# A change to a kernel

A Trainium2 kernel in raw Bass. Each change is traced through the code before it is run; then its result is given, and at the end why.

## The inputs

From the reference program:

~~~python
D_MODEL = 1024
BATCH = 1
SEQ = 2048
DEPTH = 1
DEC_BATCH = 8
DEC_SEQ = 16
PAST_LEN = 512
CHUNK = 64
QBLOCK = 128
N_HEADS = 8
QK_NOPE = 64
QK_ROPE = 32
V_DIM = 64
Q_LORA = 256
KV_LORA = 256
ROPE_THETA = 10000.0
MLA_WIDTH = N_HEADS * V_DIM
ATTN_SCALE = 1.0 / math.sqrt(QK_NOPE + QK_ROPE)
POOL_WINDOWS = (2, 4, 8, 16)
N_POOL_GROUPS = 4
POOL_WIDTH = D_MODEL - MLA_WIDTH
POOL_GROUP_W = POOL_WIDTH // N_POOL_GROUPS
POOL_HIST = max(POOL_WINDOWS) - 1
IN_WIDTH = Q_LORA + KV_LORA + QK_ROPE + POOL_WIDTH
D_FF = 2816
CONV_W = 3
PLE_DIM = 256
ALPHA = (2 * DEPTH) ** 0.25
BETA = (8 * DEPTH) ** -0.25
LN_EPS = 1e-5
RMS_EPS = 1e-6
NEG = -1e30
kernel_name = "mla_pool_convffn_deepnorm_stream_step"
_drawn_inputs = setup_inputs
def setup_inputs(seed: int = 0) -> dict:
    key = jax.random.key(seed)
    ks = jax.random.split(key, 32)
    f32 = jnp.float32
    nrm = lambda k, shape, std: jax.random.normal(k, shape, f32) * std
    return {
        "x_prompt": nrm(ks[0], (BATCH, SEQ, D_MODEL), 1.0),
        "x_sample": nrm(ks[1], (DEC_BATCH, DEC_SEQ, D_MODEL), 1.0),
        "cache_ckv": nrm(ks[2], (DEPTH, DEC_BATCH, PAST_LEN, KV_LORA), 1.0),
        "cache_krope": nrm(ks[3], (DEPTH, DEC_BATCH, PAST_LEN, QK_ROPE), 1.0),
        "state_pool": nrm(ks[4], (DEPTH, DEC_BATCH, POOL_HIST, POOL_WIDTH), 1.0),
        "state_ffn_conv": nrm(ks[5], (DEPTH, DEC_BATCH, CONV_W - 1, 2 * D_FF), 1.0),
        "p_prompt": nrm(ks[6], (DEPTH, BATCH, SEQ, PLE_DIM), 1.0),
        "p_sample": nrm(ks[7], (DEPTH, DEC_BATCH, DEC_SEQ, PLE_DIM), 1.0),
        "w_in": nrm(ks[8], (DEPTH, D_MODEL, IN_WIDTH), D_MODEL ** -0.5),
        "g_q": 1.0 + nrm(ks[9], (DEPTH, Q_LORA), 0.02),
        "w_q_b": nrm(ks[10], (DEPTH, Q_LORA, N_HEADS * (QK_NOPE + QK_ROPE)), Q_LORA ** -0.5),
        "g_kv": 1.0 + nrm(ks[11], (DEPTH, KV_LORA), 0.02),
        "w_kv_b": nrm(ks[12], (DEPTH, KV_LORA, N_HEADS * (QK_NOPE + V_DIM)), KV_LORA ** -0.5),
        "w_pool": nrm(ks[13], (DEPTH, N_POOL_GROUPS, POOL_GROUP_W, POOL_GROUP_W), POOL_GROUP_W ** -0.5),
        "s_pool": 1.0 + nrm(ks[14], (DEPTH, POOL_WIDTH), 0.02),
        "w_o": nrm(ks[15], (DEPTH, D_MODEL, D_MODEL), BETA * D_MODEL ** -0.5),
        "ln1_g": 1.0 + nrm(ks[16], (DEPTH, D_MODEL), 0.02),
        "ln1_b": nrm(ks[17], (DEPTH, D_MODEL), 0.02),
        "w_up": nrm(ks[18], (DEPTH, D_MODEL, 2 * D_FF), D_MODEL ** -0.5),
        "w_dw": nrm(ks[19], (DEPTH, CONV_W, 2 * D_FF), CONV_W ** -0.5),
        "b_dw": nrm(ks[20], (DEPTH, 2 * D_FF), 0.02),
        "w_down": nrm(ks[21], (DEPTH, D_FF, D_MODEL), BETA * D_FF ** -0.5),
        "w_pg": nrm(ks[22], (DEPTH, D_MODEL, D_MODEL), D_MODEL ** -0.5),
        "w_pe": nrm(ks[23], (DEPTH, PLE_DIM, D_MODEL), BETA * PLE_DIM ** -0.5),
        "ln2_g": 1.0 + nrm(ks[24], (DEPTH, D_MODEL), 0.02),
        "ln2_b": nrm(ks[25], (DEPTH, D_MODEL), 0.02),
    }
def setup_inputs(seed=0):
    import zlib
    import numpy as np
    out = dict(_drawn_inputs(seed))
    spreads = {}
    factors = {'cache_krope': 4.322,
     'g_q': 8.0,
     'g_kv': 2.817,
     's_pool': 8.0,
     'ln1_g': 2.822,
     'ln1_b': 2.811,
     'b_dw': 7.138,
     'ln2_g': 2.847,
     'ln2_b': 2.806}
    for name, (base, spread) in spreads.items():
        noise = np.random.default_rng([zlib.crc32(name.encode()), seed]).standard_normal(out[name].shape)
        drawn = base * np.exp(spread * noise) if base else spread * noise
        out[name] = __import__('jax').numpy.asarray(drawn.astype(out[name].dtype))
    for name, factor in factors.items():
        out[name] = (out[name] * factor).astype(out[name].dtype)
    return out
~~~

## The kernel

This version passes the check below. Parts that the changes do not touch are left out, as marked.

~~~python
from contextlib import ExitStack
import concourse.bass as bass
from concourse import mybir
F32 = mybir.dt.float32
F32R = mybir.dt.float32r
ACT = mybir.ActivationFunctionType
ALU = mybir.AluOpType
AX = mybir.AxisListType
P = 128
D = 1024
KD = D // P
SEQ = 2048
# ... lines 13 to 24 left out
FT = FF // P
# ... lines 26 to 1600 left out
AHEAD_W = ("A11", "A12", "S2", "S1", "S3", "S4", "A22")
AHEAD_SUMS = ("S3", "S1", "S2", "S4")
AHEAD_HIGHS = ("A11", "A12", "A22", "S3", "S1", "S2", "B11", "B21", "S4")
AHEAD_POOL = ("S3", "S1", "S2")
def mix(nc, g, pre, hand, odd, x_in_ffn):
    with ExitStack() as ctx:
# ... lines 1607 to 1642 left out
        ahead_raw = {"A11": idle_m[0][:, H[0]], "A12": idle_m[0][:, H[1]], "S1": idle_m[1][:, H[0]],
                     "A22": idle_m[1][:, H[1]], "S3": x_raw[:, 1, H[0]], "S2": x_raw[:, 1, H[1]],
                     "S4": x_raw[:, 0, H[0]]}
# ... lines 1646 to 1741 left out
        def _(pool):
# ... lines 1743 to 1797 left out
            pool.tensor_tensor(a["S3"], a["A11"], a["S1"], ALU.subtract).then_inc(ahead_sum, 1)
# ... lines 1799 to 1807 left out
            pool.tensor_tensor(a["S4"], a["A12"], a["S2"], ALU.subtract).then_inc(ahead_sum, 1)
# ... lines 1809 to 1873 left out
        def _(dve):
# ... lines 1875 to 1939 left out
            for name in ("A11", "A12", "A22", "B11", "B21", "S4"):
# ... lines 1941 to 1963 left out
                if first:
                    wait_piece(pe, KD + 1)
                pe.wait_ge(split_lo, at(t, 2, 1))
                pe.wait_ge(prod, at(t - 1, 2, 1))
                for k in range(2):
                    for i in range(2):
                        mm = product(pe, ps_e[i][:, :], (e_hi[:, u, k, :], e_lo[:, u, k, :]),
                                     (W_E[k][0][:, H[i]], W_E[k][1][:, H[i]]), k == 0, k == 1)
                mm.then_inc(emb, 1)
            def turn(t, u):
                pe.wait_ge(shifted, at(t, 1, 0))
                for i in range(2):
                    pe.wait_ge(tlo, at(t - 1, 2, i))
                    for k in range(4):
                        mm = pe.transpose(ps_t[i][:, k * P:(k + 1) * P],
                                          work[:, u, (4 * i + k) * P:(4 * i + k + 1) * P], ident[:, :])
                    mm.then_inc(turned, 1)
            def gates(t, first=False):
                pe.wait_ge(sig, at(t - 1, 2, 1))
                for k in range(KD):
                    if first:
                        wait_piece(pe, KD + 2 + k)
                    if k % 4 == 0:
                        pe.wait_ge(tlo, at(t, 2, k // 4))
                    for i in range(2):
                        mm = product(pe, ps_g[i][:, :], (t_hi[:, k, :], t_lo[:, k, :]),
                                     (W_G[k][0][:, H[i]], W_G[k][1][:, H[i]]), k == 0, k == KD - 1)
                mm.then_inc(gated, 1)
            def step(t, u):
                mix(t + 1, parts=range(0, KD - 2))
                turn(t, u)
                mix(t + 1, parts=range(KD - 2, KD))
                embed(t, u)
                gates(t)
            mix(1)
            pe.wait_ge(const_in, 48)
            turn(0, 0)
            embed(0, 0, True)
            gates(0, True)
            with pe.Fori(0, 7) as it:
                step(2 * it + 1, 1)
                step(2 * it + 2, 0)
            step(TT - 2, 1)
            embed(TT - 1, 0)
            turn(TT - 1, 0)
            gates(TT - 1)
            for _ in range(MIX_WARM):
                pe.matmul(ps_m[0][:, :], t_hi[:, 0, :], W_G[0][0][:, H[0]], start=True, stop=True, skip_group_check=True)
def phase_mix(nc, g):
    pass
BLOCKS = (6, 6, 5)
FIRST = (0, 6, 12)
BW = BLOCKS[0] * P
HALF_K = KD // 2
HALVES = [n * P // 2 for n in BLOCKS]
PRODUCTS = 7
A11, A12, S2, S1, S3, S4, A22 = range(PRODUCTS)
B11, B21, T2, T1, T3, B22, T4 = range(PRODUCTS)
HT = P // 2
TILE_X = HALF_K * HT
XW = BLOCKS[0] * TILE_X
PAIRS_F = FT // 2
LAST = PAIRS_F - 1
MIX_WARM = 28
def phase_ffn(nc, g):
    pass
def flat(t):
    return t.rearrange("p a b -> p (a b)")
def weight_slot(w_first, hand, j):
    if j < 6:
        cols = slice(CW * (j % 2), CW * (j % 2 + 1))
        return tuple(t[:, cols] for t in w_first[j // 2])
    return tuple(flat(t)[:, 2 * XW:2 * XW + CW] for t in (hand.hi, hand.lo))
def token_slot(hand, odd, j):
    if j in (B11, B21):
        return tuple(flat(t)[:, j * XW:(j + 1) * XW] for t in (hand.hi, hand.lo))
    at0 = (0 if j == T2 else 2) * XW
    return flat(odd)[:, at0:at0 + XW], flat(odd)[:, at0 + XW:at0 + 2 * XW]
def operand_rows(g, b, j):
    name, c, width = {B11: ("q_t", 0, 3), B21: ("q_t", 1, 3), B22: ("q_t", 2, 3),
# ... lines 2044 to 2050 stand in the diff
def ffn(nc, g, hand, w_first, odd, x_in):
    assert sum(BLOCKS) == TT
    with ExitStack() as ctx:
        ar = Arena(nc, ctx, "ff")
        sb, bank, sem = ar.sb, ar.bank, ar.sem
        w = [weight_slot(w_first, hand, j) for j in range(PRODUCTS)]
        w_raw = sb("w_raw", [P, PRODUCTS + 1, CW])
        x_own = sb("x_own", [P, 6, XW], F32R)
        x_sets = [token_slot(hand, odd, j) for j in (B11, B21, T2, T1)] \
            + [(x_own[:, 2 * n, :], x_own[:, 2 * n + 1, :]) for n in range(3)]
        d_own = sb("d_own", [P, 2, CW], F32R)
        last_odd = odd[:, 3, :]
        d_pieces = [(last_odd[:, 0:CW], last_odd[:, CW:2 * CW]), (last_odd[:, 2 * CW:3 * CW], last_odd[:, 3 * CW:4 * CW]),
                    (d_own[:, 0, :], d_own[:, 1, :]),
                    tuple(flat(t)[:, 2 * XW + CW:2 * XW + 2 * CW] for t in (hand.hi, hand.lo))]
        d_raw = sb("d_raw", [P, CW])
        h_hi, h_lo = sb("h_hi", [P, 2, BW], F32R), sb("h_lo", [P, 2, BW], F32R)
        cv = [sb("cv_a", [P, BW]), sb("cv_b", [P, BW])]
        hist = sb("hist", [P, PAIRS_F, 4, 2 * ROWS])
        y_early = hand.raw.rearrange("p a b -> p (a b)").rearrange("p (t d) -> p t d", d=D)
        y_own = sb("y", [P, BLOCKS[0] - 4, D])
        y = [y_early[:, t, :] if t < 4 else y_own[:, t - 4, :] for t in range(BLOCKS[0])]
        up = [sb("up_a", [P, 2 + BW]), sb("up_b", [P, 2 + BW])]
        carry = sb("carry", [P, 2, FT, 2])
        taps = sb("taps", [P, 2, FT, 4])
        ln_g, ln_b = sb("ln_g", [P, D]), sb("ln_b", [P, D])
        stats, mv = sb("stats", [P, BLOCKS[0], 12]), sb("mv", [P, BLOCKS[0], 2])
        var_eps, rstd, power = sb("var_eps", [P, BLOCKS[0]]), sb("rstd", [P, BLOCKS[0]]), sb("power", [P, 1])
        neg_mean, offset = sb("neg_mean", [P, BLOCKS[0]]), sb("offset", [P, BLOCKS[0]])
        ps_x = [bank("u0"), bank("u1")]
        ps_y, ps_z = bank("uy"), bank("uz")
        ps_d = [bank(f"d{i}") for i in range(4)]
        const_in, ln_in, hist_in, met = sem("const_in"), sem("ln_in"), sem("hist_in"), sem("met")
        raw_in = {j: sem(f"raw_in{j}") for j in (A11, A12, S1)}
        raw_in22 = [sem("raw_in22_0"), sem("raw_in22_1")]
        d_in = sem("d_in")
        y_in, st_y, st_c = sem("y_in"), sem("st_y"), sem("st_c")
        combined, whi = sem("combined"), sem("whi")
        wlo_dve, wlo_pool = sem("wlo_dve"), sem("wlo_pool")
        dhi, dlo = sem("dhi"), sem("dlo")
        xhi, xlo_dve, xlo_pool = sem("xhi"), sem("xlo_dve"), sem("xlo_pool")
        prod, copied, joined = sem("prod"), sem("copied"), sem("joined")
        begun, conv = sem("begun"), sem("conv")
        carried = sem("carried")
        silu, mul = sem("silu"), sem("mul")
        hhi, hlo = sem("hhi"), sem("hlo")
        down, added = sem("down"), sem("added")
        stat, aggr, eps = sem("stat"), sem("aggr"), sem("eps")
        rs, offs = sem("rs"), sem("offs")
        centred, scaled, shifted = sem("centred"), sem("scaled"), sem("shifted")
        cleared, powered = sem("cleared"), sem("powered")
        H = (slice(0, 512), slice(512, 1024))
        def per_f(b, f, per, k):
            return (b * FT + f + 2) * per + k + 1
        def per_pair(b, p, per, k):
            return (FIRST[b] * PAIRS_F + BLOCKS[0] + p * BLOCKS[b]) * per + k + 1
        def before_pair(b, p):
            if isinstance(p, int) and p == 0:
                return per_pair(b - 1, LAST, 1, BLOCKS[b - 1] - 1) if b else BLOCKS[0]
            return per_pair(b, p - 1, 1, BLOCKS[b] - 1)
        def split_n(b, f, j):
            return (b * FT + f + 1) * PRODUCTS + j + 1
        def done_n(b, f):
            return b * FT + f + 2
        def sum_n(b, f, k):
            return (b * FT + f + 2) * 4 + k + 1
        def low_done(b, f, j):
            done, roles = (wlo_pool, POOL_W) if j in POOL_W else (wlo_dve, DVE_W)
            return done, (b * FT + f + 1) * len(roles) + roles.index(j) + 1
        def down_n(b, p, m):
            return (b * PAIRS_F + p + 1) * 4 + m + 1
        def following(b, f, by):
            if isinstance(f, int) and f + by >= FT:
                return b + 1, f + by - FT
            return b, f + by
        def prompt_w(b):
            return BLOCKS[b] * P - (SAMPLE if b == 2 else 0)
        def sample_rows(buf):
            at0 = 2 + prompt_w(2)
            return buf[:, at0:at0 + ROWS * (NEW + 2)].rearrange("p (r t) -> p r t", t=NEW + 2)
# ... lines 2131 to 2269 left out
        def _(pool):
            pool.sem_inc(combined, 3 * 4)
            pool.sem_inc(dlo, 4)
            if POOL_W:
                pool.sem_inc(wlo_pool, 2 * len(POOL_W))
            pool.memset(power[:, :], -0.5).then_inc(powered, 1)
            pool.wait_ge(powered, 1)
            def weight_low(b, f, pb, pf, j):
                if j in POOL_W and not (b == 0 and isinstance(f, int) and f == 1):
                    pool.wait_ge(whi, split_n(pb, pf, j))
                    pool.tensor_tensor(w[j][1], w_raw[:, j, :], f32(w[j][0]), ALU.subtract).then_inc(wlo_pool, 1)
            def combine(b, f, pf, par, ops=range(4)):
                pb, pf_ = following(b, f, -1)
                a11, a12, s1, a22 = w_raw[:, A11, :], w_raw[:, A12, :], w_raw[:, S1, :], raw22(par)
                s2, s3, s4 = w_raw[:, S2, :], w_raw[:, S3, :], w_raw[:, S4, :]
                if 0 in ops:
                    pool.wait_ge(combined, sum_n(pb, pf_, 3))
                    pool.wait_ge(raw_in[A11], 16 * (b * FT + f + 1))
                    pool.wait_ge(raw_in[S1], 16 * (b * FT + f + 1))
                    weight_low(b, f, pb, pf_, S3)
                    pool.wait_ge(*low_done(pb, pf_, S3))
                    pool.tensor_tensor(s3, a11, s1, ALU.subtract).then_inc(combined, 1)
                    pool.wait_ge(combined, sum_n(b, f, 0))
                    pool.wait_ge(raw_in22[par], 16 * (b * PAIRS_F + pf + 1))
                    pool.tensor_tensor(s1, s1, a22, ALU.add).then_inc(combined, 1)
                    pool.wait_ge(combined, sum_n(b, f, 1))
                    pool.tensor_tensor(s2, s1, a11, ALU.subtract).then_inc(combined, 1)
                if 3 in ops:
                    pool.wait_ge(combined, sum_n(b, f, 2))
                    pool.wait_ge(raw_in[A12], 16 * (b * FT + f + 1))
                    weight_low(b, f, pb, pf_, S4)
                    pool.wait_ge(*low_done(pb, pf_, S4))
                    pool.tensor_tensor(s4, a12, s2, ALU.subtract).then_inc(combined, 1)
            def down_lows(b, p, parts):
                for m in parts:
                    pool.wait_ge(dhi, down_n(b, p, m))
                    hi, lo = down_piece(b, p, m)
                    pool.tensor_tensor(lo, d_raw[:, :], f32(hi), ALU.subtract).then_inc(dlo, 1)
            def tokens(b, roles):
                w_ = BLOCKS[b] * TILE_X
                for j in roles:
                    hi, lo = (t[:, 0:w_] for t in x_sets[j])
                    pool.wait_ge(xhi, PRODUCTS * b + j + 1)
                    pool.tensor_tensor(lo, f32(lo), f32(hi), ALU.subtract).then_inc(xlo_pool, 1)
            def offsets(b, tiles):
                pool.wait_ge(ln_in, 32)
                for t in tiles:
                    n = FIRST[b] + t + 1
                    pool.wait_ge(eps, n)
                    pool.tensor_tensor(rstd[:, t:t + 1], var_eps[:, t:t + 1], power[:, :], ALU.pow).then_inc(rs, 1)
                    pool.wait_ge(rs, n)
                    pool.tensor_tensor(offset[:, t:t + 1], neg_mean[:, t:t + 1], rstd[:, t:t + 1], ALU.mult)\
                        .then_inc(offs, 1)
            def scale(b, tiles):
                for t in tiles:
                    pool.wait_ge(centred, FIRST[b] + t + 1)
                    pool.tensor_tensor(y[t], y[t], ln_g[:, :], ALU.mult).then_inc(scaled, 1)
            tokens(0, POOL_X[0:1])
            combine(0, 1, 0, 1)
            tokens(0, POOL_X[1:])
            for b in range(3):
                if b > 0:
                    tokens(b, POOL_X)
                if b > 0:
                    offsets(b - 1, range(BLOCKS[b - 1]))
                    scale(b - 1, range(0, 2))
                combine(b, 2, 1, 0, (0, 1, 2))
                down_lows(b, 0, (0,))
                combine(b, 2, 1, 0, (3,))
                if b > 0:
                    scale(b - 1, range(2, 4))
                down_lows(b, 0, (1, 2))
                if b > 0:
                    scale(b - 1, range(4, BLOCKS[b - 1]))
                down_lows(b, 0, (3,))
                with pool.Fori(0, LAST - 1) as q:
                    combine(b, 2 * q + 3, q + 1, 1)
                    combine(b, 2 * q + 4, q + 2, 0, (0, 1, 2))
                    down_lows(b, q + 1, (0,))
                    combine(b, 2 * q + 4, q + 2, 0, (3,))
                    down_lows(b, q + 1, (1, 2, 3))
                combine(b, FT - 1, LAST, 1)
                if b < 2:
                    combine(b + 1, 0, 0, 0, (0, 1, 2))
                down_lows(b, LAST, (0,))
                if b < 2:
                    combine(b + 1, 0, 0, 0, (3,))
                down_lows(b, LAST, (1, 2, 3))
                if b < 2:
                    combine(b + 1, 1, 0, 1)
            for t in range(BLOCKS[2]):
                offsets(2, (t,))
                if t > 0:
                    scale(2, (t - 1,))
            scale(2, (BLOCKS[2] - 1,))
        @block.scalar
        def _(act):
            for s, n in ((copied, 4), (carried, 2)):
                act.sem_inc(s, 2 * n)
            act.sem_inc(whi, 2 * PRODUCTS)
            act.sem_inc(dhi, 4)
            act.sem_inc(xhi, 2)
            def weights(b, f, roles, pf=None, par=None):
                for j in roles:
                    raw = w_raw[:, j, :]
                    if j == A22:
                        act.wait_ge(raw_in22[par], 16 * (b * PAIRS_F + pf + 1))
                        raw = raw22(par)
                    elif j in (A11, A12):
                        act.wait_ge(raw_in[j], 16 * (b * FT + f + 1))
                    else:
                        act.wait_ge(combined, sum_n(b, f, {S3: 0, S1: 1, S2: 2, S4: 3}[j]))
                    nb, nf = following(b, f, -1)
                    act.wait_ge(prod, per_f(nb, nf, PRODUCTS, j))
                    act.activation(w[j][0], raw, ACT.Copy).then_inc(whi, 1)
            def down_highs(b, p, parts):
                for m in parts:
                    act.wait_ge(d_in, 16 * (down_n(b, p, m) - 4))
                    if at_end(b, p):
                        act.wait_ge(prod, per_f(2, FT - 1, PRODUCTS, A12 if m < 2 else S2))
                    else:
                        act.wait_ge(down, before_pair(b, p))
                    act.activation(down_piece(b, p, m)[0], d_raw[:, :], ACT.Copy).then_inc(dhi, 1)
            def tokens(b, roles):
                w_ = BLOCKS[b] * TILE_X
                for j in roles:
                    act.wait_ge(x_in[j], 16 * (b + 1))
                    hi, lo = (t[:, 0:w_] for t in x_sets[j])
                    act.activation(hi, f32(lo), ACT.Copy).then_inc(xhi, 1)
            def copy(b, f, par, k):
                s, right, j = ((0, 0, A11), (0, 1, S2), (1, 1, S3), (1, 0, A22))[k]
                pb, pf = following(b, f, -1)
                act.wait_ge(conv, per_f(pb, pf, 4, 1 if s == 0 else 3))
                act.wait_ge(prod, per_f(b, f, PRODUCTS, j))
                for dst, src in halves_of(b, s, right, ps_x[par]):
                    op = act.activation(dst, src, ACT.Copy)
                op.then_inc(copied, 1)
            def carry_in(b, f, p, i, s):
                pb, pf = following(b, f, -1)
                at_f = slice(f, f + 1) if isinstance(f, int) else ds(f, 1)
                act.wait_ge(conv, per_f(pb, pf, 4, 1 if s == 0 else 3))
                act.wait_ge(carried, per_f(pb, pf, 2, s))
                act.activation(up[s][:, 0:2], carry[:, s, at_f, :], ACT.Copy)
                if b == 2:
                    act.wait_ge(hist_in, 64)
                    act.activation(sample_rows(up[s])[:, :, 0:2], history_rows(p, i, s), ACT.Copy)
            def carry_out(b, f, p, i, s):
                pw = prompt_w(b)
                at_f = slice(f, f + 1) if isinstance(f, int) else ds(f, 1)
                if b == 2:
                    act.activation(history_rows(p, i, s), sample_rows(up[s])[:, :, NEW:NEW + 2], ACT.Copy)
                act.activation(carry[:, s, at_f, :], up[s][:, pw:pw + 2], ACT.Copy).then_inc(carried, 1)
            def begin(b, f, p, i, s):
                pw = prompt_w(b)
                at_f = slice(f, f + 1) if isinstance(f, int) else ds(f, 1)
                out = cv[s]
                act.wait_ge(joined, per_f(b, f, 4, 3))
                if s == 1:
                    act.wait_ge(copied, per_f(b, f, 4, 3))
                nb, nf = following(b, f, -1)
                if s == 0:
                    act.wait_ge(hlo, done_n(nb, nf))
                else:
                    act.wait_ge(mul, done_n(nb, nf))
                scale, bias = taps[:, s, at_f, 2:3], taps[:, s, at_f, 3:4]
                op = act.activation(out[:, 0:pw], up[s][:, 2:2 + pw], ACT.Identity, scale=scale, bias=bias)
                if b == 2:
# ... lines 2437 to 2461 left out
            def period(b, f, p, i, before, x_next=False, centring=None):
# ... lines 2463 to 2496 left out
                if more:
                    weights(nb, nf, (S3,))
# ... lines 2499 to 2502 left out
                if more:
                    weights(nb, nf, (S4,))
# ... lines 2505 to 2522 left out
        def _(dve):
# ... lines 2524 to 2531 left out
            def weights(b, f, roles, par=None):
                for j in roles:
                    if j in POOL_W:
# ... lines 2535 to 2544 left out
            def join(b, f, par, k):
                s, right, bank, j, c = ((0, 0, ps_z, A12, 0), (0, 1, ps_y, S1, 1), (1, 1, ps_y, S3, 2),
                                        (0, 1, ps_z, S4, 2))[k]
# ... lines 2548 to 2598 left out
            def period(b, f, par, before, adds=None, x_next=False, after_last=False, shifts=((), (), (), ())):
# ... lines 2600 to 2637 left out
                if more:
                    weights(nb, nf, (S3,))
# ... lines 2640 to 2647 left out
                if more:
                    weights(nb, nf, (S4,))
# ... lines 2650 to 2678 left out
        def _(pe):
            pe.sem_inc(prod, 2 * PRODUCTS)
            pe.sem_inc(down, BLOCKS[0])
            def multiply(b, f, par, roles, opening=False):
# ... lines 2683 to 2685 left out
                for j in roles:
# ... lines 2687 to 2700 left out
                    elif j == S3:
                        pe.wait_ge(copied, per_f(b, f, 4, 1))
                    elif j == S4:
# ... lines 2704 to 2706 left out
                    bank = {A12: ps_z, S4: ps_z, S1: ps_y}.get(j, ps_x[par])[:, 0:hw]\
# ... lines 2708 to 2711 left out
                    for k in range(HALF_K):
                        cols = slice(k * P, (k + 1) * P)
                        mm = product(pe, bank, (w_hi[:, cols], w_lo[:, cols]), (x_hi[:, :, k, :], x_lo[:, :, k, :]),
                                     k == 0 and j in (A11, A12, S1, S4), k == HALF_K - 1, skip_group_check=True)
# ... lines 2716 to 2731 left out
            before_downs, after_downs = (A11, A12, S2, S1, S3), (S4, A22)
            for b in range(3):
# ... lines 2734 to 2736 left out
                multiply(b, 0, 0, (S2, S1, S3, S4, A22), opening=True)
# ... lines 2738 to 2843 left out
~~~

## The check

Each version is built for the chip and then run in the instruction-level simulator with its race detector on. The run must end, and the outputs must be finite and agree with the reference within bounds. A version can fail by a data race, a semaphore race, a deadlock, NaN or inf, wrong values, a read of memory that it has not written, or a refusal by the build. The simulator fills memory that was never written with NaN and refuses most reads of bytes that still belong to an earlier tile. The race detector takes semaphore waits and drains, with what follows from them, as order. Queue order serves between TensorE's matmuls and transposes, except in the row-tile case below; on another engine it does not order a compute instruction's write after an earlier compute instruction's read, whatever the distance. It also counts as data races, when nothing orders them, two engines on one PSUM bank and 32-partition quadrant, reads included; two matmuls from different row tiles of one tiling mode into one bank and quadrant; and two Pool instructions in which different Q7 cores both read or both write the same 16 partitions, the cores being counted from each operand's start partition. A wait on an engine's compute instruction covers its earlier compute instructions. Most reads of SBUF or PSUM bytes last written under another tensor's name are refused, padding included.

## Change 1, to the kernel above

~~~diff
--- before.py
+++ after.py
@@ -2044,7 +2044,7 @@
                       T2: ("x1_t", 0, 4), T1: ("x1_t", 1, 4), T3: ("x1_t", 2, 4), T4: ("x1_t", 3, 4)}[j]
     rows = g[name].rearrange("a t -> (a t)").rearrange("(n p c) -> p n c", p=P, c=width * TILE_X)
     return rows[:, FIRST[b]:FIRST[b] + BLOCKS[b], c * TILE_X:(c + 1) * TILE_X]
-POOL_W = ()
+POOL_W = (S3, S4)
 DVE_W = tuple(j for j in range(PRODUCTS) if j not in POOL_W)
 POOL_X = (T1, T3, T4)
 DVE_X = (T2, B22)
~~~

### Trace

1. The diff has one hunk, one line: `POOL_W` goes from `()` to `(S3, S4)`, indices 4 and 5. By derivation `DVE_W` becomes (A11, A12, S2, S1, A22). Touched are the low halves `w[4][1]` and `w[5][1]`, reads of `w_raw[:, 4, :]` and `w_raw[:, 5, :]`, the semaphores `wlo_pool` and `wlo_dve`, and `low_done`. No buffer or bank changes size.

2. Operand legality. The Pool instruction is `pool.tensor_tensor(w[j][1], w_raw[:, j, :], f32(w[j][0]), ALU.subtract)`. All three operands lie in SBUF, and Pool's `down_lows` uses the same shape of instruction. The Trainium skill's PSUM page bars Pool only from PSUM, so that is legal.

3. Do the opening counts fit? Pool runs `pool.sem_inc(wlo_pool, 2 * len(POOL_W))`, giving 4. `low_done(0, 0, S3)` is (0+0+1)*2+0+1 = 3, and S4 gives 4. Both are met by the opening increment, for weights prepared ahead. `combine(0, 1, 0, 1)` skips `weight_low` through `f == 1`, consistent with that. Act's opening `whi` is 14, and `split_n(0, 0, S4)` is 7+5+1 = 13. The start closes.

4. First real trip: `combine(0, 2, ...)` has pb=0, pf_=1. Pool waits `whi` at 2*7+4+1 = 19, writes the low of S3 and raises `wlo_pool` to 5. `low_done(0,1,S3)` is 2*2+0+1 = 5. The S4 low raises it to 6, and its target is 6. Thus each combine produces the lows of the preceding f, just before overwriting that raw sum.

5. Can Pool overwrite a low that TensorE still reads? Act waits `prod` at `per_f(nb, nf, PRODUCTS, j)` before the new high and then increments `whi`. Pool waits on that `whi`, so the previous product is ordered before the new low. The raw overwrite follows `pool.wait_ge(*low_done(...))`, so the two Pool accesses are also ordered by a semaphore.

6. Formerly the S3 wait was on `wlo_dve` and also covered DVE's earlier read of raw S2. Is `s2` now overwritten too soon? `combine` still waits `raw_in[S1]` first. That load must follow DVE's read of raw S1, and DVE's S2 read presumably comes before it; the load's waits and DVE's order are in omitted lines. No printed line shows a race here.

7. Middle trip, q=5: `combine(b, 13, 6, 1)` makes the lows of f=12, and `combine(b, 14, 7, 0, (0, 1, 2))` makes the S3 low of 13. `down_lows(b, 6, (0,))` follows, then the S4 low of 13. Does that inner wait close a cycle? `dhi` for pair 6 needs the downs of pair 5. The printed split `before_downs, after_downs = (A11, A12, S2, S1, S3), (S4, A22)` puts downs ahead of S4 in a period, but the period's body is omitted. No cycle can be shown in the middle.

8. Block change: after `combine(b, FT - 1, LAST, 1)` has made the lows of FT-2, `combine(b + 1, 0, ...)` has pb=b+1, pf_=-1, which gives the same counts as (b, FT-1). It makes the lows of the block's last f, S3 in ops 0 and S4 in op 3. Both calls stand under `if b < 2`.

9. Last block, b=2. `LAST` is FT/2-1, and `Fori(0, LAST - 1)` reaches combine f = 2*(LAST-2)+4 = FT-2. Then comes `combine(2, FT - 1, ...)`, which makes the lows of FT-2. Both combines for b+1 are skipped. What remains is `down_lows(2, LAST, ...)`, `offsets` and `scale`. Nothing on Pool makes the S3 and S4 lows of (2, FT-1).

10. Counting with FT=22 (D_FF 2816 / 128): 66 weight groups, numbered 0 to 65. Combines run for 1 to 65, and the first skips its lows, so 64*2 = 128 increments. With the opening 4, `wlo_pool` ends at 132. `low_done(2, 21, S3)` asks for (44+21+1)*2+1 = 133, and S4 asks for 134.

11. Could DVE supply the missing two? Its `weights` branches at `if j in POOL_W:`, whose body is omitted. `low_done` directs every S3 and S4 consumer to `wlo_pool`, and Pool's fully printed block has no other increment. The TensorE wait is in omitted lines too, but the S3 product reads `w_lo`, so it needs that count.

12. Forecast: the early and middle counts agree exactly. The final period lacks S3 and S4 lows on every schedule: TensorE should stand at 133 while the semaphore stays at 132, and the output path behind it stops. A race from the shifted DVE cover is only possible, so a hang ranks first.

Verdict before the run: it deadlocks (chance of passing: 4 in 100).

### Result

The version deadlocked.

~~~text
DeadlockException: Deadlock detected!
simulate(): machine quiescent with 8 timeline(s) still parked — deadlock:
  The program has branches, so an instruction said to be still to come may never run.
  Core 0: PE is stuck at I-23955 (EventSemaphore, just before kernel.py:48): ff_wlo_pool (Sem206) is 132 and must be >= 133. Everything found on this core that adds to it has run; PL I-17159 (TensorTensor, kernel.py:2280) is the last in program order.
  Core 0: ACT is stuck at I-19459 (Activation, kernel.py:2405): ff_prod (Sem212) is 473 and must be >= 474. PE I-23967 (Matmult, kernel.py:50) would add 1, but comes 12 instructions after I-23955, where PE is stuck; 2 more instructions would add to it.
  Core 0: DVE is stuck at I-21222 (EventSemaphore, just before kernel.py:2553): ff_prod (Sem212) is 473 and must be >= 474. PE I-23967 (Matmult, kernel.py:50) would add 1, but comes 12 instructions after I-23955, where PE is stuck; 2 more instructions would add to it.
  Core 0: PL is stuck at I-17169 (TensorTensor, kernel.py:2307): ff_dhi (Sem207) is 135 and must be >= 136. ACT I-19463 (Activation, kernel.py:2392) would add 1, but comes 3 instructions after I-19459, where ACT is stuck.
  Core 0: SP is stuck at I-16425 (DMACopy, kernel.py:2263): ff_carried (Sem217) is 134 and must be >= 136. ACT I-19469 (Activation, kernel.py:2421) would add 1, but comes 8 instructions after I-19459, where ACT is stuck; 1 more instruction would add to it.
~~~

## Trying a fix

Steps 9 to 11 found this fault. On the PE line `ff_wlo_pool` is 132 and must be >= 133, step 10's target for S3 of (2, 21). S4 would then need 134. A repair must supply both Pool subtractions when `b == 2`.

~~~diff
--- before.py
+++ after.py
@@ -2352,7 +2352,11 @@
                 if b < 2:
                     combine(b + 1, 0, 0, 0, (0, 1, 2))
+                else:
+                    weight_low(b, FT, b, FT - 1, S3)
                 down_lows(b, LAST, (0,))
                 if b < 2:
                     combine(b + 1, 0, 0, 0, (3,))
+                else:
+                    weight_low(b, FT, b, FT - 1, S4)
                 down_lows(b, LAST, (1, 2, 3))
                 if b < 2:
~~~

The added subtractions raise `wlo_pool` to 133 and 134 after `whi` reaches 467 and 468, both within Act's final 469. Their places around `down_lows(b, LAST, (0,))` match the other blocks. The failing run let Pool finish three last-pair downs, so the first does not need these lows. Remaining risks are Act's left-out order and a race in the tail, where `down_piece` uses other buffers; both look small. Chance of passing: 88 in 100.

The patched version passed the check.

The pass confirms that the final period gets both lows, and it shows no deadlock or race in the tail; the patched version was not run on a chip. The patch cures the fault and gives up no part of the change. The forecast's "Act's final 469" counts `weights` calls for A11, A12, S2, S1 and A22 that stand in left-out lines. No run tested either added call alone.

## Why change 1 failed

The deciding rule is that a wait for at least a count passes only if the increments up to that count are made. It comes from the code's arithmetic and the message. Before the change `POOL_W` was empty, so all lows were counted on `wlo_dve` and none depended on a later `combine`. A chip would hang too: the Trainium skill's page on debugging hangs names an unsatisfiable semaphore wait as a cause.

The trace in hindsight. The forecast was right. Steps 9 and 10 decided it, and both hold. Step 6 rested on omitted load and DVE lines ("presumably"), step 7 on the omitted period body, step 11 on the omitted DVE branch and TensorE wait. The message settles step 11: everything found that adds to `wlo_pool` had run, and PE waits for it. The run reached the last period, so the inner waits of step 7 closed no cycle before it. The patch leaves the waits of `combine` that step 6 asks about as the change has them, and the simulator found no race on raw S2 in the patched version.

To carry over. When work moves to a producer that makes item f only while handling item f + 1, count its increments through the last item of the last block and check that something still makes that item after the final guarded call.
